# A change to a kernel

A Trainium2 kernel in raw Bass. Each change is traced through the code before it is run; then its result is given, and at the end why.

## The inputs

From the reference program:

~~~python
D_MODEL = 1024
BATCH = 1
SEQ = 512
DEPTH = 1
GRID_W = 64
CTX_LEN = 256
D_MIX = D_MODEL
GLA_WIDTH = D_MIX // 2
GLA_HEADS = 4
GLA_DV = GLA_WIDTH // GLA_HEADS
GLA_DK = GLA_DV // 2
GLA_QK = GLA_HEADS * GLA_DK
GLA_LOWRANK = 16
GLA_TAU = 16.0
GLA_CHUNK = 64
SC_WIDTH = D_MIX - GLA_WIDTH
D_FF = 2816
EPS = 1e-6
COL_K = 0
COL_V = COL_K + GLA_QK
COL_AF = COL_V + GLA_WIDTH
COL_AB = COL_AF + GLA_LOWRANK
COL_Q = COL_AB + GLA_LOWRANK
COL_OG = COL_Q + GLA_QK
COL_SB = COL_OG + GLA_WIDTH
COL_SC = COL_SB + SC_WIDTH
COL_SX = COL_SC + SC_WIDTH
D_IN = COL_SX + SC_WIDTH
POOL_WINDOWS = (2, 4, 8, 16)
N_POOL_GROUPS = len(POOL_WINDOWS)
POOL_WIDTH = D_MODEL
POOL_GROUP = POOL_WIDTH // N_POOL_GROUPS
HEAD_DIM = 64
N_Q_HEADS = D_MODEL // HEAD_DIM
N_KV_HEADS = 2
GQA_GROUP = N_Q_HEADS // N_KV_HEADS
WINDOW = 128
BLOCK = 128
ROPE_DIM = HEAD_DIM // 4
ROPE_THETA = 500000.0
Q_WIDTH = N_Q_HEADS * HEAD_DIM
KV_WIDTH = N_KV_HEADS * HEAD_DIM
CONV_WIDTH = 3
def setup_inputs(seed=0):
    out = dict(first_inputs(seed))
    for name, value in second_inputs(seed + 1).items():
        if name != "x":
            out[name + "_2"] = value
    return out
def setup_inputs(seed=0):
    import zlib
    import numpy as np
    out = dict(_drawn_inputs(seed))
    spreads = {}
    factors = {'b_af': 3.888,
     'b_ab': 5.084,
     'g_head': 3.786,
     'b_sc': 8.0,
     'b_cf': 8.0,
     'attn_norm_2': 2.886,
     'b_gate_2': 3.86,
     'q_norm_2': 8.0,
     'k_norm_2': 8.0,
     'sinks_2': 52.571,
     'conv_b_2': 5.133,
     'ffn_norm_2': 3.351}
    for name, (base, spread) in spreads.items():
        noise = np.random.default_rng([zlib.crc32(name.encode()), seed]).standard_normal(out[name].shape)
        drawn = base * np.exp(spread * noise) if base else spread * noise
        out[name] = jnp.asarray(drawn.astype(out[name].dtype))
    for name, factor in factors.items():
        out[name] = (out[name] * factor).astype(out[name].dtype)
    return out
~~~

## The kernel

This version passes the check below. Parts that the changes do not touch are left out, as marked.

~~~python
import concourse.bass as bass
from concourse import mybir
from contextlib import ExitStack
import numpy as np
F32 = mybir.dt.float32
F32R = mybir.dt.float32r
I32 = mybir.dt.int32
ALU = mybir.AluOpType
ACT = mybir.ActivationFunctionType
AX = mybir.AxisListType
P = 128
D = 1024
T = 512
TC = 256
KT = D // P
EPS = 1e-6
GH, DK, DV = 4, 64, 128
TAU = 16.0
CHUNKS = T // P
ALL_CHUNKS = (T + TC) // P
FF = 2816
FT = FF // P
GRID = 64
ROWS = T // GRID
QH, HD = 16, 64
KV = 2
# ... lines 27 to 81 left out
    same = lambda n: (i[:, None] // n) == (i[None, :] // n)
# ... lines 83 to 91 left out
class Order:
    def __init__(self, engine, semaphore):
        self.engine, self.semaphore, self.count, self.loop = engine, semaphore, 0, None
# ... lines 95 to 97 left out
    def wait(self):
        self.engine.wait_ge(self.semaphore, self.count if self.loop is None else self.loop[0] * self.loop[1] + self.count)
# ... lines 100 to 103 left out
        self.count, self.loop = self.base + self.loop[1] * self.turns, None
def build_program(nc, a, out):
# ... lines 106 to 123 left out
    small = sb("small", [P, 96])
# ... lines 125 to 134 left out
    dec = sb("dec", [P, GH, ALL_CHUNKS])
# ... lines 136 to 138 left out
    head_root, head_rinv = sb("head_root", [P, CHUNKS, GH]), sb("head_rinv", [P, CHUNKS, GH])
# ... lines 140 to 148 left out
    N = region(14, [("norm_sq", [P, 2, T], F32), ("norm_acc", [P, T], F32), ("norm_root", [P, T], F32),
                    ("norm_rinv", [P, T], F32), ("norm_t", [P, 2, T], F32)],
               [("g_e", [P, 2, T], F32), ("g_z", [P, 2, T], F32), ("g_att", [P, T], F32), ("g_qe", [P, T], F32),
# ... lines 152 to 154 left out
    M = {}
    with ExitStack() as mix1:
# ... lines 157 to 159 left out
        M |= region(44, [("ada_first", [P, 5, KT, 2 * P], F32), ("cond_wide", [P, KT, 32], F32)],
                    [("p1", [P, GH, T], F32), ("p2", [P, GH, T], F32), ("G", [P, ALL_CHUNKS, 512], F32),
                     ("SS", [P, CHUNKS, 512], F32), ("ada", [P, 2, 2, 512], F32)],
                    [("yg_hi", [P, 4, T], F32R), ("yg_lo", [P, 4, T], F32R), ("og", [P, GH, T], F32)])
        M |= region(2, [("ada_acc_0", [P, 512], F32)])
        M |= region(24, [("x_tok", [P, ALL_CHUNKS, D], F32)],
                    [("v_tok", [P, ALL_CHUNKS, 512], F32), ("B", [P, GH, T + TC], F32)],
                    [("mo", [P, KT, T], F32)])
        M |= region(8, [("ctxT", [P, KT, TC], F32)], [("k_ctx", [P, GH, TC], F32), ("s_tmp", [P, 512], F32)], [("oT", [P, GH, T], F32)])
# ... lines 169 to 184 left out
                    [("scores_sb", [P, 8, 2 * P], F32)])
        scope.pop()
    sb("region_mixers_and_ffn", [P, 96 * 256])
    norm_sq, norm_acc, norm_root, norm_rinv, norm_t, g_e, g_z, g_att, g_qe, ada_acc_1, kd, v2, pt_sb, share = N.values()
    hc_hi, hc_lo, ys_hi, ys_lo, p1, p2, yg_hi, yg_lo = (M[k] for k in (
# ... lines 190 to 195 stand in the diff
    ada_acc = (M["ada_acc_0"], ada_acc_1) * 3 + (norm_root, norm_rinv)
    pl_hi, pl_lo, y2_hi, y2_lo, ya, qkv, rinv_2, ga, squares2, qT, kT, pw, rot, scores_sb = (M[k] for k in (
        "pl_hi", "pl_lo", "y2_hi", "y2_lo", "ya", "qkv", "rinv_2", "ga", "squares2", "qT", "kT", "pw", "rot", "scores_sb"))
    ps = ctx.enter_context(nc.psum_tensor("ps", [P, 8, 512], F32))
    def const(name, n=1, rows=P):
        return cst[0:rows, CONST[name]:CONST[name] + n]
# ... lines 202 to 204 left out
    def taken(step):
        return 2 * step + 2 + (step + 1) // LV
    TURN_BANKS = [0, 1, 6, 7, 0, 1, 6, 7, 0, 1, 6, 1, 6, 1]
    PAIR_ORDER = [4, 5, 6, 7, 0, 1, 2, 3]
    PAIR_BANKS = {4: 2, 5: 2, 6: 4, 7: 4, 0: 5, 1: 2, 2: 4, 3: 1}
# ... lines 210 to 215 stand in the diff
                  ("conv_w_2_a", 0, 88, row("conv_w_2")[0:88, :]), ("conv_w_2_b", 0, 44, row("conv_w_2")[88:132, :])]
    PAR_DMAS = len(PAR_LOADS)
    sems = {}
    def S(name):
        if name not in sems:
            sems[name] = ctx.enter_context(nc.semaphore(name))
        return sems[name]
    def columns(w, first):
        return lambda i: (w[0:D, bass.ds(first + P * i, P)].rearrange("(k p) m -> p k m", p=P), KT)
    def rows(w, first, n):
# ... lines 226 to 237 left out
    PHASES = [
        ("low", 1, 1, columns(w_in, COL_AF)), ("k", 2, 1, columns(w_in, COL_K)), ("q", 2, 1, columns(w_in, COL_Q)),
        ("v", 4, 1, rows(w_in, COL_V, 2)),
        ("branch", 16, 4, [columns(w_in, c) for c in (COL_OG, COL_SB, COL_SC, COL_SX)]),
        ("out_s", 4, 1, quarters(a["w_out"], 4 * P)), ("out_g", 4, 1, quarters(a["w_out"], 0)),
        ("up", 44, 2, [columns(a["w_up"], 0), columns(a["w_up"], FF)]),
        ("down", DOWN_UNITS, 1, down_pieces(a["w_down"])),
        ("q2a", 4, 1, rows(w_in2, COL2_Q, 2)), ("q2b", 4, 1, rows(w_in2, COL2_Q + 512, 2)),
        ("kv2", 2, 1, rows(w_in2, COL2_KV, 4)),
        ("pool", 4, 1, columns(w_in2, 0)), ("gp_first", 2, 1, columns(w_in2, COL2_GP)),
        ("pool_late", 4, 1, columns(w_in2, 4 * P)), ("gp_early", EARLY - 2, 1, columns(w_in2, COL2_GP + 2 * P)),
        ("wpool", 2, 1, rows(a["w_pool_2"], 0, 4)), ("gp", 8 - EARLY, 1, columns(w_in2, COL2_GP + EARLY * P)),
# ... lines 250 to 254 left out
    FIRST, at = {}, 0
    for name, n, _, _ in PHASES:
        FIRST[name] = at
        at += n
    UNITS = at
# ... lines 260 to 263 left out
    PIECE_SLOTS, DOWN_SLOTS, DOWN_FIRST = 5, 2, 24
    ada_loaded = [S(f"ada_loaded_{s}") for s in range(PIECE_SLOTS)]
    def ada_place(n):
        if n < DOWN_FIRST:
            s = n % PIECE_SLOTS
            return (ada[:, s, :, :] if s < 2 else v_tok[:, 2 * (s - 2):2 * (s - 2) + 2, :]), ada_loaded[s], n // PIECE_SLOTS + 1
        n -= DOWN_FIRST
        s = n % DOWN_SLOTS
        return (f_acc, f_act)[s][:, :, :], ada_first_loaded[3 + s], 1 + n // DOWN_SLOTS + 1
    def load_ada(engine, n):
        chunk, k = n // 4, 2 * (n % 4)
        place, loaded, _ = ada_place(n)
        engine.dma_start(place, a["w_ada"][k * P:(k + 2) * P, 2048 + 512 * chunk:2560 + 512 * chunk]
                         .rearrange("(k p) m -> p k m", p=P)).then_inc(loaded, 16)
    def pieces_after(u):
        first = {3: 0, 4: 5, 5: 9, 6: 9, 7: 13, 8: 21, 9: DOWN_FIRST}
        return range(first[u], first[u + 1]) if u in first and u + 1 in first else ()
    def load_par_rows(engine, half):
        engine.wait_ge(S("rows_cleared"), 1)
        for name, first, n, src in PAR_LOADS[half::2]:
            r = PAR[name] + first
            engine.dma_start(par_rows[r % P:r % P + n, r // P, :], src).then_inc(S("par_loaded"), 16)
# ... lines 286 to 300 left out
    MIX_BANKS = [0, 1, 2, 3, 7, 4, 5, 6]
    KEPT = MIX_BANKS.index(7)
    HEAD_PARTS = [slice(0, QH // 2), slice(QH // 2, QH), slice(QH, NQK)]
# ... lines 304 to 327 left out
    def _(sp):
        def load_unit(u, slot, source):
            src, n = source
# ... lines 331 to 333 left out
            sp.dma_start(raw[:, slot, 0:used].rearrange("p (k m) -> p k m", k=n), src).then_inc(raw_loaded[slot], 16)
# ... lines 335 to 340 left out
        for i, n in enumerate(PAIR_ORDER):
# ... lines 342 to 347 left out
            elif i == 5:
                sp.dma_start(x_tok[:, CHUNKS:, :], a["ctx"].rearrange("(t p) d -> p t d", p=P)).then_inc(S("ctx_loaded"), 16)
            elif i == 6:
                load_unit(1, 1, columns(w_in, COL_K)(0))
        for name, n, period, source in PHASES:
# ... lines 353 to 357 left out
            if u0 + n <= FIRST["out_s"]:
                for i in range(n):
# ... lines 360 to 363 left out
                    for n_piece in pieces_after(u0 + i):
                        if n_piece >= PIECE_SLOTS:
                            sp.wait_ge(S("ada_added"), 2 * (n_piece - PIECE_SLOTS) + 2)
# ... lines 367 to 386 left out
        for n, (k0, k1, t0, t1) in enumerate(OUT_GROUPS):
            sp.wait_ge(S("result_copied"), n + 1)
            cols = slice(k0 * P, k1 * P)
# ... lines 390 to 393 left out
    def _(pool):
# ... lines 395 to 414 left out
        def residual_odd():
            for m in range(1, KT, 2):
                pool.wait_ge(S("branch_normed"), m + 1)
                pool.tensor_tensor(xT[:, m, :], xT[:, m, :], norm_t[:, 1, :], ALU.add).then_inc(S("x_ready_pool"), 1)
# ... lines 419 to 430 left out
    def _(pe):
# ... lines 432 to 437 left out
        def channels(dst, slot, hi, lo, tiles=range(KT), first=0, last=KT - 1):
# ... lines 439 to 446 left out
        def two_units(u, i, banks, before=lambda at: None):
# ... lines 448 to 469 left out
        def ada_sum(chunk):
            pe.wait_ge(S("ada_added"), 8 * chunk + 8)
# ... lines 472 to 503 left out
        def turn_inputs(ns):
            for n in ns:
# ... lines 506 to 515 left out
                for r in range(4):
                    if n < 8:
                        src = x_tok[:, r, n * P:(n + 1) * P]
                    elif n < 10:
                        if r == 3:
                            continue
                        src = par_rows[:, 3 * (n - 8) + r, :]
                    else:
                        k = 2 * (n - 10) + r // 2
                        src = x_tok[:, CHUNKS + r % 2, k * P:(k + 1) * P]
# ... lines 526 to 613 left out
        pe.wait_ge(S("gate_min"), ALL_CHUNKS)
        for i in range(4):
            u = FIRST["v"] + i
            wait_unit(u)
            for kk in range(2):
                k = 2 * i + kk
                for t in range(ALL_CHUNKS):
                    if i == kk == 0 and t in (0, 4):
                        pe.wait_ge(S("proj_copied"), 4 if t == 0 else 12)
                    hi, lo, tt = (h_hi, h_lo, t) if t < CHUNKS else (hc_hi, hc_lo, t - CHUNKS)
# ... lines 624 to 630 left out
        def branch(tile, part):
            n, half = part // 2, part % 2
            u = FIRST["branch"] + 4 * tile + n
            if half == 0:
# ... lines 635 to 637 left out
                elif n == 0:
                    pe.wait_ge(S("sums_copied"), ALL_CHUNKS)
# ... lines 640 to 654 left out
        def states(n, c):
# ... lines 656 to 658 left out
            keys = (g_qe, g_att)[n % 2]
# ... lines 660 to 665 left out
        pe.wait_ge(S("v_copied"), ALL_CHUNKS)
        turn_keys(0)
        for n, c in enumerate(STATE_ORDER):
            if n + 1 < ALL_CHUNKS:
# ... lines 670 to 672 left out
        def level(c, n):
# ... lines 674 to 679 left out
            else:
                pe.wait_ge(S("state_read"), ALL_CHUNKS)
            for h in range(GH):
                for bank, at, half_at in ((4, 0, 1), (5, DK, 0)):
                    zh = z[at:at + DK, h, :]
# ... lines 685 to 687 left out
        def diagonal(c):
            if c >= 1:
                pe.wait_ge(S("head_scaled"), c)
            for h in range(GH):
                mm = nc.tensor.matmul(ps[:, 6, h * P:(h + 1) * P], p2[0:DK, h, c * P:(c + 1) * P],
                                      p1[0:DK, h, c * P:(c + 1) * P], start=True, stop=True)
# ... lines 694 to 705 stand in the diff
            for h in range(GH):
                mm = nc.tensor.matmul(ps[:, 6, h:h + 1], c_sc[:, h * P:(h + 1) * P], const("head_mean"), start=True, stop=True)
            mm.then_inc(S("o_ss"), 1)
        def head_spread(c):
            pe.wait_ge(S("o_inverted"), c + 1)
# ... lines 711 to 714 left out
        def out_tile(name, m, hi, lo, ready):
# ... lines 716 to 719 left out
            for k in range(4):
                if m == 0:
                    pe.wait_ge(S("y_ready"), ready + k + 1)
                at = k * 256 + (m % 2) * P
                mm = triple(ps[:, MIX_BANKS[m], :], w_hi[:, u % 2, at:at + P], w_lo[:, u % 2, at:at + P],
# ... lines 725 to 729 left out
        for c in range(CHUNKS):
            for n in range(LV):
                level(c, n)
                if c < CHUNKS - 1:
                    branch(c + 1, n)
                elif n >= 2:
                    if n == 2:
                        pe.wait_ge(S("branch_act"), 2 * CHUNKS)
                        pe.wait_ge(S("branch_dve"), 3 * CHUNKS)
# ... lines 739 to 745 left out
            if c < CHUNKS - 1:
# ... lines 747 to 749 left out
        head_sums(CHUNKS - 1)
        out_tile("out_s", 6, ys_hi, ys_lo, 0)
        head_spread(CHUNKS - 1)
        pe.wait_ge(S("head_scaled"), CHUNKS)
# ... lines 754 to 760 left out
        def ffn(i, up, down, modulation, between):
            base, f = FT * i, FIRST[up]
# ... lines 763 to 782 left out
            g = FIRST[down]
# ... lines 784 to 804 left out
        def token_units(name, n_k, width, bank, first_wait, after=lambda i: None):
# ... lines 806 to 838 left out
        def turn_heads(n):
# ... lines 840 to 843 left out
            for r in range(4):
                src = qkv[:, n // 2, (4 * (n % 2) + r) * P:(4 * (n % 2) + r + 1) * P] if n < 8 else \
# ... lines 846 to 870 left out
        for i in range(2):
            u = FIRST["wpool"] + i
            wait_unit(u)
            for n in range(4):
# ... lines 875 to 878 left out
                for kk in range(2):
                    at = ((g % 2) * 2 + kk) * 256 + m * P
# ... lines 881 to 885 left out
        def scores(s):
# ... lines 887 to 892 left out
            for i in range(4):
                h = 4 * g + i
                rows = slice((h % 2) * HD, (h % 2) * HD + HD)
                dst = ps[:, 2 + i % 2, (i // 2) * 256 + (0 if n else P):(i // 2) * 256 + 256]
# ... lines 897 to 899 left out
        def turn_probs(s):
# ... lines 901 to 906 left out
            for i in range(4):
                if i == 2 and s >= 2 and s % 2 == 0:
                    pe.wait_ge(S("share_copied"), s // 2)
                for half in halves(n):
                    at = (i % 2) * 256 + half * P
# ... lines 912 to 915 left out
        def weigh(s):
# ... lines 917 to 920 left out
            at = (2 * g % 4) * P
# ... lines 922 to 990 left out
    def _(act):
        order = Order(act, S("scalar_order"))
        def activate(*args, **kw):
            return nc.scalar.activation(*args, **kw)
        act.dma_start(cst[:, 0:P], a["consts"][:, 0:P]).then_inc(S("consts_loaded"), 16)
        act.dma_start(cst[:, P:], a["consts"][:, P:]).then_inc(S("consts_loaded"), 16)
        def square(k, m, src, wait, n=T):
            wait(m)
            acc, buffers = squares_of(k)
            dst = buffers[:, m % 2, 0:n]
# ... lines 1001 to 1007 left out
            elif m == 0:
                if k >= 2:
                    act.wait_ge(S("norm_ss"), k)
                dst = acc[:, 0:n]
            elif m >= 3:
                act.wait_ge(S("norm_added"), added(k, m - 2))
            activate(dst, src(m), ACT.Square).then_inc(S("norm_squared"), 1)
        def load_sqrt(i):
            activate(small[:, 82 + i:83 + i], const("one"), ACT.Sqrt).then_inc(S("sqrt_loaded"), 1)
# ... lines 1017 to 1022 left out
        def shifted(i, m, dst, shift, n=T):
            act.wait_ge(S("norm_scaled"), KT * i + m + 1)
            activate(dst[:, m, :], normed(m)[:, 0:n], ACT.Identity, bias=shift(m)).then_inc(S("h_hi_ready"), 1)
# ... lines 1026 to 1068 left out
        def copy_k(j):
            act.wait_ge(S("units_done"), FIRST["k"] + j + 1)
            bank = 2 - 2 * j
            for i in range(2):
                activate(p2[0:DK, 2 * j + i, :], ps[i * DK:(i + 1) * DK, bank, :], ACT.Copy).then_inc(S("proj_copied"), 1)
                activate(k_ctx[0:DK, 2 * j + i, :], ps[i * DK:(i + 1) * DK, bank + 1, 0:TC], ACT.Copy).then_inc(S("proj_copied"), 1)
# ... lines 1075 to 1088 left out
        act.wait_ge(S("gate_abs"), ALL_CHUNKS)
        for f, kw in ((ACT.Exp, {"scale": -1.0}), (ACT.Ln, {"bias": const("one")})):
            for i in range(2):
                ins = activate(G[:, 3 * i:3 * i + 3, :], G[:, 3 * i:3 * i + 3, :], f, **kw)
                if f == ACT.Exp:
                    order.done(ins)
                else:
                    ins.then_inc(S("gate_log"), 1)
# ... lines 1097 to 1102 left out
        for j in range(2):
            act.wait_ge(S("units_done"), FIRST["q"] + j + 1)
            for i in range(2):
                activate(p1[0:DK, 2 * j + i, :], ps[i * DK:(i + 1) * DK, 6 + j, :], ACT.Copy, scale=DK ** -0.5)\
                    .then_inc(S("proj_copied"), 1)
        act.wait_ge(S("gate_done"), 2)
        def key_decay(n):
            act.wait_ge(S("ke_offset"), n + 1)
            e = g_e[:, n % 2, :]
            activate(e, e, ACT.Exp, scale=-1.0 / TAU).then_inc(S("ke_decay"), 1)
        for n in range(ALL_CHUNKS):
# ... lines 1114 to 1116 left out
                key_decay(1)
        act.wait_ge(S("units_done"), FIRST["v"] + 4)
        act.wait_ge(S("ada_added"), 2 * DOWN_FIRST)
        for c in range(ALL_CHUNKS):
            activate(v_tok[:, c, :], ps[:, 2 + c, :], ACT.Copy).then_inc(S("v_copied"), 1)
        for n in range(ALL_CHUNKS):
# ... lines 1123 to 1130 stand in the diff
            activate((g_qe, g_att)[n % 2][:, :], ps[:, 4 + 3 * (n % 2), :], ACT.Copy).then_inc(S("ket_copied"), 1)
        def exp_level(step):
            if step >= LV * CHUNKS:
                return
            act.wait_ge(S("offset_ready"), step + 1)
            e = g_e[:, step % 2, :].rearrange("p (g s t) -> p g s t", s=2, t=LEVELS[step % LV])
# ... lines 1137 to 1139 left out
            activate(decay[:, :, 1, :], e[:, :, 1, :], ACT.Exp, scale=const("sign")).then_inc(S("e_ready"), 1)
            activate(decay[:, :, 0, :], e[:, :, 0, :], ACT.Exp, scale=const("nsign")).then_inc(S("e_ready"), 1)
        def query_decay(c):
            if c == 0:
                act.wait_ge(S("state_mm"), ALL_CHUNKS)
            else:
                act.wait_ge(S("outputs_mm"), c)
            activate(g_qe[:, :].rearrange("p (h t) -> p h t", h=GH), B[:, :, c * P:(c + 1) * P], ACT.Exp,
                     scale=1.0 / TAU).then_inc(S("qe_decay"), 1)
        def branch_in(i):
            u = FIRST["branch"] + 4 * i
            act.wait_ge(S("units_done"), u + 1)
            activate(og[:, i, :], ps[:, 0, :], ACT.Tanh, scale=0.5).then_inc(S("branch_act"), 1)
# ... lines 1153 to 1158 left out
        def branch_center(i):
# ... lines 1160 to 1162 left out
            activate(c_acc[:, :], c_p[:, :], ACT.Identity, scale=column("w_sc", 4 + i), bias=column("b_sc", i))\
# ... lines 1164 to 1171 left out
        def head_square(c):
            act.wait_ge(S("o_copied"), c + 1)
            act.wait_ge(S("branch_dve"), 3 * min(c + 1, CHUNKS - 1) + 1)
            if c == CHUNKS - 1:
# ... lines 1176 to 1182 left out
        for c in range(CHUNKS):
# ... lines 1184 to 1198 left out
        copy_output(CHUNKS - 1)
        head_square(CHUNKS - 1)
        head_roots(CHUNKS - 1)
# ... lines 1202 to 1210 left out
        def copy_rinv(k, dst):
            act.wait_ge(S("rinv_spread"), {2: 1, 5: 2, 6: 3}[k])
            activate(dst, ps[:, stat_bank(k), :], ACT.Copy).then_inc(S("rinv_ready"), 1)
# ... lines 1214 to 1223 left out
        def ffn_pair(i, up, j, s, n):
            if i == 0:
                act.wait_ge(S("units_done"), j * 2 + (FIRST[up] + 1))
# ... lines 1227 to 1229 left out
            activate(f_acc[:, s, :], ps[:, 2 * s, :] if i == 0 else norm_t[:, s, :], ACT.Identity,
                     scale=column("w_cf_a", j + 4 * FT) if i == 0 else column("conv_w_2_b", j),
# ... lines 1232 to 1243 left out
        def ffn(i, up):
            with act.Fori(0, FT // 2) as turn:
                activate(small[:, 84 + i:85 + i], const("one"), ACT.Silu).then_inc(S("silu_loaded"), 1)
# ... lines 1247 to 1250 left out
        for n in range(DOWN_FIRST, ADA_PIECES):
            if n >= DOWN_FIRST + DOWN_SLOTS:
                act.wait_ge(S("ada_added"), 2 * (n - DOWN_SLOTS) + 2)
# ... lines 1254 to 1256 left out
        activate(trig[:, 5, :], trig[:, 3, :], ACT.Sin, scale=-1.0, bias=const("half_pi")).then_inc(S("sines_ready"), 1)
        load_sqrt(0)
        post_squares(4, lambda m: act.wait_ge(*down_ready("down", m)), mo2, lambda m: (m + 7) % 8)
        for m in range(KT):
            act.wait_ge(*x_done(1, m))
            activate(h_hi[:, m, :], xT[:, m, :], ACT.Copy, scale=column("attn_norm_2", m)).then_inc(S("h_hi_ready"), 1)
        for m in range(KT):
            square(5, m, lambda m: xT[:, m, :], lambda m: act.wait_ge(*x_done(1, m)))
        def head_squares(i):
            cols = HEAD_PARTS[i]
            cols = slice(cols.start * HD, cols.stop * HD)
            for t in range(BLOCKS):
                act.wait_ge(S("qkv_copied"), 4 * i + t + 1 if i < 2 else 2 * t + 9)
                activate(squares2[:, t, cols], qkv[:, t, cols], ACT.Square).then_inc(S("qk_squared"), 1)
        def head_part_roots(i):
            act.wait_ge(S("qk_summed"), i + 1)
            act.wait_ge(S("head_eps_ready"), 1)
            for t in range(BLOCKS):
                v = small[:, t * NQK + HEAD_PARTS[i].start:t * NQK + HEAD_PARTS[i].stop]
                activate(v, v, ACT.Sqrt, bias=head_eps[:, t:t + 1], scale=1.0 / HD).then_inc(S("qk_rooted"), 1)
        for n, (name, cols) in enumerate((("q2a", slice(0, 512)), ("q2b", slice(512, 1024)))):
            act.wait_ge(S("units_done"), FIRST[name] + 4)
            for t in range(BLOCKS):
                activate(qkv[:, t, cols], ps[:, 4 * n + t, :], ACT.Copy).then_inc(S("qkv_copied"), 1)
# ... lines 1281 to 1287 left out
        for t in range(BLOCKS):
            activate(qkv[:, t, 1024:1152], ps[:, t, 0:P], ACT.Copy).then_inc(S("qkv_copied"), 1)
            activate(v2[:, t, :], ps[:, t, P:2 * P], ACT.Copy, scale=token_rinv[:, 5, t:t + 1]).then_inc(S("qkv_copied"), 1)
# ... lines 1291 to 1296 left out
        def gate(s):
            act.wait_ge(S("gate_scaled"), s + 1)
            activate(ga[:, s % 8, :], ga[:, s % 8, :], ACT.Tanh, scale=0.5, bias=half_gate_bias[:, s:s + 1]).then_inc(S("gate_tanh"), 1)
# ... lines 1300 to 1331 left out
        def probs(s):
# ... lines 1333 to 1335 left out
            for i in range(4):
                t = scores_sb[:, (s % 2) * 4 + i, keys]
                activate(t, t, ACT.Exp, bias=stat(s, 1)[:, i:i + 1], accum_out=stat(s, 2)[:, i:i + 1]).then_inc(S("probs_ready"), 1)
            if s % 2:
                act.wait_ge(S("sink_offset"), s // 2 + 1)
                part = att_stat[:, n % 2, 3, 8 * (s // 2 % 2):8 * (s // 2 % 2) + 8]
                activate(part, part, ACT.Exp).then_inc(S("sink_part"), 1)
# ... lines 1343 to 1373 left out
        for m in range(KT):
            act.wait_ge(*x_done(2, m))
            activate(h_hi[:, m, :], xT[:, m, :], ACT.Copy, scale=column("ffn_norm_2", m)).then_inc(S("h_hi_ready"), 1)
# ... lines 1377 to 1386 left out
    def _(dve):
        order = Order(dve, S("vector_order"))
        vec = nc.vector
        vec.memset(cond_wide[:, :, :], 0.0).then_inc(S("cond_cleared"), 1)
        vec.memset(par_rows[:, :, :], 0.0).then_inc(S("rows_cleared"), 1)
        vec.memset(small[:, 80:81], 0.0).then_inc(S("f_hi_ready"), 2)
        vec.memset(small[:, 81:82], 0.0).then_inc(S("f_ready"), 2)
        def turned_out(n):
            dve.wait_ge(S("turned"), n + 1)
            bank = TURN_BANKS[n]
            if n < 8:
                dst, src = xT[:, n, :], ps[:, bank, :]
            else:
                dst, src = par[:, 3 * (n - 8) * P:3 * (n - 7) * P], ps[:, bank, 0:3 * P]
            vec.tensor_copy(dst, src).then_inc(S("turned_out"), 1)
# ... lines 1402 to 1406 left out
        def add_square(k, m, n):
# ... lines 1408 to 1411 left out
            vec.tensor_tensor(acc[:, 0:n], acc[:, 0:n], buffers[:, m % 2, 0:n], ALU.add).then_inc(S("norm_added"), 1)
# ... lines 1413 to 1425 left out
        def low_part(i, m, hi, lo, shift, n=T):
# ... lines 1427 to 1429 left out
            vec.scalar_tensor_tensor(lo[:, m, :], normed(m)[:, 0:n], shift(m), hi[:, m, :].bitcast(F32),
                                     ALU.add, ALU.subtract).then_inc(S("h_ready"), 1)
        def modulated(k, i, src, scale, shift, hi, lo, n=T):
# ... lines 1433 to 1452 left out
        for i in range(2):
            ins = vec.scalar_tensor_tensor(scale_in[:, i, :], mod[:, 8:16, i], 1.0, column("g_pre_mix", 0, KT), ALU.add, ALU.mult)
            if i == 0:
                order.done(ins)
        ins.then_inc(S("mod_ready"), 1)
# ... lines 1458 to 1462 left out
        for m in range(KT):
            if m % 2 == 0:
                dve.wait_ge(S("ada_turned"), m // 2 + 2)
                add_bias(slice(m, m + 2), ROW_BANKS[2 + m // 2]).then_inc(S("shift_ready"), 1)
# ... lines 1467 to 1474 left out
        gate_min = B[:, :, :].rearrange("p h t -> p (h t)").rearrange("p (c n) -> p c n", c=ALL_CHUNKS)
        def ada_piece(n):
            place, loaded, turns = ada_place(n)
            dve.wait_ge(loaded, 16 * turns)
            chunk = n // 4
            acc = ada_acc[chunk][:, :]
            if n % 4 == 0 and 2 <= chunk < 6:
                dve.wait_ge(S("ada_out"), chunk - 1)
            for kk in range(2):
                k = 2 * (n % 4) + kk
                w, s = place[:, kk, :], cond[:, k, 0:1]
                if k == 0:
                    ins = vec.tensor_scalar(acc, w, s, None, ALU.mult)
                else:
                    dve.wait_ge(S("ada_added"), 2 * n + kk)
                    ins = vec.scalar_tensor_tensor(acc, w, s, acc, ALU.mult, ALU.add)
                ins.then_inc(S("ada_added"), 1)
        def late_bias(chunks, bank):
            dve.wait_ge(S("ada_out"), chunks.stop)
            cols = slice(4 * chunks.start, 4 * chunks.stop)
            order.done(vec.tensor_tensor(mod[:, 16 + cols.start:16 + cols.stop, 0], ps[:, bank, cols],
                                         column("b_ada", 16 + cols.start, cols.stop - cols.start), ALU.add))
            order.wait()
        def late_modulation():
            late_bias(slice(0, 6), 1)
            order.done(vec.tensor_tensor(gate_out[:, 0, :], mod[:, 16:24, 0], column("g_post_mix", 0, KT), ALU.mult))
            vec.scalar_tensor_tensor(scale_in[:, 2, :], mod[:, 32:40, 0], 1.0, column("g_pre_ffn", 0, KT), ALU.add, ALU.mult)\
                .then_inc(S("mod_ready"), 1)
        def ffn_gate():
            late_bias(slice(6, 8), 0)
            order.done(vec.tensor_tensor(gate_out[:, 1, :], mod[:, 40:48, 0], column("g_post_ffn", 0, KT), ALU.mult))
            order.wait()
        for c in range(ALL_CHUNKS):
# ... lines 1508 to 1511 left out
        vec.tensor_copy(p1[DK:P, :, :], p2[0:DK, :, :]).then_inc(S("p_copied"), 1)
        vec.tensor_copy(k_ctx[DK:P, :, :], k_ctx[0:DK, :, :]).then_inc(S("p_copied"), 1)
# ... lines 1514 to 1516 left out
        dve.wait_ge(S("gate_min"), ALL_CHUNKS)
        for i in range(2):
            dve.wait_ge(S("gate_log"), i + 1)
            cs = slice(3 * i, 3 * i + 3)
            vec.tensor_tensor(G[:, cs, :], gate_min[:, cs, :], G[:, cs, :], ALU.subtract).then_inc(S("gate_done"), 1)
        dve.wait_ge(S("proj_copied"), 12)
        vec.tensor_copy(p2[DK:P, :, :], p1[0:DK, :, :]).then_inc(S("p_copied"), 1)
        Bc = B[:, :, :].rearrange("p h (c t) -> p h c t", t=P)
        def ends(cs):
            order.done(vec.tensor_copy(dec[0:DK, :, cs], Bc[0:DK, :, cs, P - 1]))
            order.done(vec.tensor_copy(dec[DK:P, :, cs], Bc[DK:P, :, cs, 0]))
            order.wait()
        def ke_offset(n, c):
            if n >= 2:
                dve.wait_ge(S("ke_ready"), n - 1)
            vec.tensor_tensor(g_e[:, n % 2, :].rearrange("p (h t) -> p h t", h=GH), Bc[:, :, c, :],
                              dec[:, :, c:c + 1].broadcast_to([P, GH, P]), ALU.subtract).then_inc(S("ke_offset"), 1)
        def ke(n, c):
# ... lines 1535 to 1538 left out
            if c >= CHUNKS:
                ins = vec.tensor_tensor(z, e, k_ctx[:, :, (c - CHUNKS) * P:(c - CHUNKS + 1) * P], ALU.mult)
            else:
                vec.tensor_tensor(z[0:DK], e[0:DK], p2[0:DK, :, c * P:(c + 1) * P], ALU.mult)
                ins = vec.tensor_tensor(z[DK:P], e[DK:P], p1[DK:P, :, c * P:(c + 1) * P], ALU.mult)
            ins.then_inc(S("ke_ready"), 1)
# ... lines 1545 to 1551 stand in the diff
            ins.then_inc(S("state_read"), 1)
        for n in range(10, EARLY_KEYS):
            ada_piece(n)
        dve.wait_ge(S("p_copied"), 3)
        dve.wait_ge(S("sums_copied"), 2)
        ends(slice(CHUNKS, ALL_CHUNKS))
        ke_offset(0, STATE_ORDER[0])
        ke_offset(1, STATE_ORDER[1])
        ada_piece(EARLY_KEYS)
        ke(0, STATE_ORDER[0])
        ke(1, STATE_ORDER[1])
        for n in range(EARLY_KEYS + 1, DOWN_FIRST):
            ada_piece(n)
# ... lines 1565 to 1570 stand in the diff
            if n >= 2:
                ke(n, c)
            if n >= 1:
                keep_state(n - 1, STATE_ORDER[n - 1])
        keep_state(ALL_CHUNKS - 1, STATE_ORDER[-1])
        def view(t, c, n):
# ... lines 1577 to 1579 left out
        def offset(step):
            if step >= LV * CHUNKS:
# ... lines 1582 to 1590 left out
        def decayed(step):
            c, n = step // LV, step % LV
            dve.wait_ge(S("e_ready"), 2 * step + 2)
            for side, src in ((1, p1), (0, p2)):
                vec.tensor_tensor(flat(g_z[:, step % 2, :], n)[:, :, :, side, :], flat(ps[:, 7, :], n)[:, :, :, side, :],
                                  view(src, c, n)[:, :, :, side, :], ALU.mult).then_inc(S("z_ready"), 1)
        def take(step):
# ... lines 1598 to 1604 left out
            for bank, side in ((4, 1), (5, 0)):
                dst = flat(g_att[:, :], n)[:, :, :, side, :]
                src = ps[:, bank, 0:256].rearrange("p (h b t) -> p h b t", h=GH, t=half)
                if n == 0:
                    ins = vec.tensor_copy(dst, src)
                else:
                    m = masks[:, n - 1, :].rearrange("p (b s t) -> p b s t", s=2, t=half)[:, :, side, :]
                    ins = vec.copy_predicated(dst, m.unsqueeze(1).broadcast_to([P, GH, P // (2 * half), half]), src)
                ins.then_inc(S("att_taken"), 1)
            if n == LV - 1:
                dve.wait_ge(S("diag_mm"), c + 1)
                dve.wait_ge(S("att_taken"), taken(step) - 1)
                vec.copy_predicated(g_att[:, :].rearrange("p (h t) -> p h t", h=GH),
                                    masks[:, 6, :].unsqueeze(1).broadcast_to([P, GH, P]),
                                    ps[:, 6, :].rearrange("p (h t) -> p h t", h=GH)).then_inc(S("att_taken"), 1)
# ... lines 1620 to 1627 stand in the diff
            vec.tensor_tensor(c_p[:, :], c_sc[:, :], ps[:, 3, :], ALU.mult).then_inc(S("branch_dve"), 1)
            vec.scalar_tensor_tensor(og[:, i, :], og[:, i, :], 1.0, ps[:, 0, :], ALU.add, ALU.mult).then_inc(S("branch_dve"), 1)
        def branch_taps(i):
            dve.wait_ge(S("conv_center"), i + 1)
            acc, p = (t[:, :].rearrange("p (r c) -> p r c", c=GRID) for t in (c_acc, c_p))
            for tap, dst, src in ((0, acc[:, :, 1:], p[:, :, :-1]), (2, acc[:, :, :-1], p[:, :, 1:])):
                order.done(vec.scalar_tensor_tensor(dst, src, column("w_sc", 4 * tap + i), dst, ALU.mult, ALU.add))
# ... lines 1635 to 1647 left out
        def head_gate(last):
            tok = slice(T - P, T) if last else slice(0, T - P)
            dve.wait_ge(S("head_scaled"), CHUNKS if last else CHUNKS - 1)
            if not last:
                dve.wait_ge(S("branch_dve"), 3 * CHUNKS)
            vec.tensor_tensor(oT[:, :, tok], oT[:, :, tok], og[:, :, tok], ALU.mult).then_inc(S("head_gated"), 1)
        dve.wait_ge(S("state_read"), ALL_CHUNKS)
# ... lines 1655 to 1673 stand in the diff
                step = LV * c + n
                if step:
                    decayed(step)
                offset(step + 2)
                if step >= 1:
# ... lines 1679 to 1691 left out
                if c == 0 and 2 <= n < 2 + CHUNKS:
                    if n > 2:
                        dve.wait_ge(S("states_done"), n - 2)
                    advance_states(n - 2)
                if n == 5 and c == CHUNKS - 1:
                    head_gate(False)
        take(LV * CHUNKS - 1)
        head_invert(CHUNKS - 1)
        head_scale(CHUNKS - 1)
# ... lines 1701 to 1704 left out
        def gated_residual(k, r, gate, mo_tile, hs):
# ... lines 1706 to 1709 left out
            for m in range(KT + 1):
                if m < KT:
                    if m >= 2:
                        dve.wait_ge(*x_done(r, m - 2))
                    src = mo_tile if m == KEPT else ps[:, MIX_BANKS[m], :]
                    vec.scalar_tensor_tensor(norm_t[:, m % 2, :], src, gate_out[:, gate, m:m + 1], norm_rinv[:, :],
                                             ALU.mult, ALU.mult).then_inc(S("branch_normed"), 1)
                if m % 2:
                    dve.wait_ge(S("branch_normed"), KT * r + m)
                    vec.tensor_tensor(xT[:, m - 1, :], xT[:, m - 1, :], norm_t[:, (m - 1) % 2, :], ALU.add)\
# ... lines 1720 to 1726 left out
        def ffn_pair(i, up, j, s, n):
            acc = f_acc[:, s, :]
            if i == 1:
                for half, dst in ((0, norm_t[:, s, :]), (1, norm_sq[:, s, :])):
                    dve.wait_ge(S("units_done"), j * 2 + (FIRST[up] + 1 + half))
                    vec.tensor_tensor(dst, ps[:, 2 * s + half, :], norm_rinv[:, :], ALU.mult).then_inc(S("up_scaled"), 1)
            dve.wait_ge(S("centered"), n + 1)
            if i == 0:
# ... lines 1735 to 1737 left out
                for dr, dc in taps:
                    cut = lambda d, n: (slice(max(0, 1 - d), n - max(0, d - 1)), slice(max(0, d - 1), n - max(0, 1 - d)))
# ... lines 1740 to 1742 left out
                    ins = vec.scalar_tensor_tensor(a2[:, ro, co], u[:, ri, ci], w, a2[:, ro, co], ALU.mult, ALU.add)
                    if (dr, dc) != taps[-1]:
                        order.done(ins)
                        order.wait()
                ins.then_inc(S("taps_done"), 1)
            else:
                for src, dst, first, sem in ((norm_t, acc, 0, "taps_done"), (norm_sq, f_act[:, s, :], FT, None)):
                    if first:
                        dve.wait_ge(S("centered_val"), n + 1 - FT)
                    for tap, d in ((1, 1), (0, 2)):
                        ins = vec.scalar_tensor_tensor(dst[:, d:], src[:, s, 0:T - d], column("conv_w_2_a", j + (tap * 2 * FT + first)),
                                                       dst[:, d:], ALU.mult, ALU.add)
                        if tap == 0 and sem:
                            ins.then_inc(S(sem), 1)
                        else:
                            order.done(ins)
                            order.wait()
            dve.wait_ge(S("silu_done"), n + 1)
            if i == 0:
                dve.wait_ge(S("units_done"), j * 2 + (FIRST[up] + 2))
# ... lines 1763 to 1807 left out
        for m in range(KT):
# ... lines 1809 to 1814 left out
            vec.tensor_tensor(xT[:, m, :], xT[:, m, :], norm_t[:, m % 2, :], ALU.add).then_inc(S("x_ready"), 1)
# ... lines 1816 to 1821 left out
        def head_part(i):
# ... lines 1823 to 1827 left out
            vec.tensor_reduce(stat, heads(squares2[:, :, :])[:, :, hs, :], AX.X, ALU.add).then_inc(S("qk_summed"), 1)
# ... lines 1829 to 1843 left out
            vec.tensor_tensor(x2, x2, r1, ALU.add).then_inc(S("qk_ready"), 1)
# ... lines 1845 to 1847 left out
        for t in range(BLOCKS):
            kh = qkv[:, t, 1024:1152].rearrange("p (h e) -> p h e", e=HD)
            for i in range(2):
                ins = vec.tensor_copy(kd[:, t, :].rearrange("p (h i e) -> p h i e", h=KV, i=2)[:, :, i, :], kh)
        ins.then_inc(S("kd_ready"), 1)
# ... lines 1853 to 1895 left out
        def maxima(s):
# ... lines 1897 to 1902 left out
            for i in range(4):
                h = 4 * g + i
                at = (i // 2) * 256
                vec.tensor_tensor_reduce(scores_sb[:, (s % 2) * 4 + i, keys], ps[:, 2 + i % 2, at + keys.start:at + 256],
                                         cst[:, CONST["band"] + keys.start:CONST["band"] + 256], 1.0, sinks[:, h:h + 1],
                                         ALU.add, ALU.max, stat[:, 0, h:h + 1]).then_inc(S("scores_taken"), 1)
# ... lines 1909 to 1911 left out
            if g % 2:
                dve.wait_ge(S("max_negated"), s + 1)
                hs = slice(4 * g - 4, 4 * g + 4)
                vec.tensor_tensor(stat[:, 3, hs], sinks[:, hs], stat[:, 1, hs], ALU.add).then_inc(S("sink_offset"), 1)
# ... lines 1916 to 1928 left out
        def pool_gated(k):
            dve.wait_ge(S("gate_tanh"), k + 1)
            vec.scalar_tensor_tensor(ya[:, k, :], ga[:, k, :], 1.0, ya[:, k, :], ALU.add, ALU.mult).then_inc(S("pool_gated"), 1)
# ... lines 1932 to 1935 left out
        for s in range(STEPS):
# ... lines 1937 to 1954 left out
            if s == STEPS - 2:
                order.wait()
                dve.wait_ge(S("o_scaled"), 2 * BLOCKS - 1)
                attention_gated(slice(0, 4), slice(2 * P, T)).then_inc(S("y2_sum"), 1)
# ... lines 1959 to 1969 left out
        attention_gated(slice(4, KT), slice(3 * P, T)).then_inc(S("y2_sum"), 1)
        for k in range(4, KT):
            y2_low(k)
        for m in range(KT):
            dve.wait_ge(S("units_done"), FIRST["out2"] + m + 1)
            vec.tensor_tensor(xT[:, m, :], xT[:, m, :], ps[:, m, :], ALU.add).then_inc(S("x_ready"), 1)
# ... lines 1976 to 1981 left out
        for m in range(KT):
            dve.wait_ge(*down_ready("down2", m))
            vec.tensor_tensor(xT[:, m, :], xT[:, m, :], ps[:, (m + 7) % 8, :], ALU.add).then_inc(S("final_ready"), 1)
# ... lines 1985 to 2004 left out
~~~

## The check

Each version is built for the chip and then run in the instruction-level simulator with its race detector on. The run must end, and the outputs must be finite and agree with the reference within bounds. A version can fail by a data race, a semaphore race, a deadlock, NaN or inf, wrong values, a read of memory that it has not written, or a refusal by the build. The simulator fills memory that was never written with NaN and refuses most reads of bytes that still belong to an earlier tile.

## Change 1, to the kernel above

~~~diff
--- before.py
+++ after.py
@@ -190,6 +190,7 @@
         "hc_hi", "hc_lo", "ys_hi", "ys_lo", "p1", "p2", "yg_hi", "yg_lo"))
     x_tok, v_tok, B, mo, G, og, SS, ctxT, k_ctx, s_tmp, oT, ada = (M[k] for k in (
         "x_tok", "v_tok", "B", "mo", "G", "og", "SS", "ctxT", "k_ctx", "s_tmp", "oT", "ada"))
+    q_up, q_down = ada[:, 0, 0, :], ada[:, 0, 1, :]
     ada_first, cond_wide = M["ada_first"], M["cond_wide"]
     par_rows, cond_rows, al, gw, c_sc, c_p, c_acc = (M[k] for k in ("par_rows", "cond_rows", "al", "gw", "c_sc", "c_p", "c_acc"))
     f_hi, f_lo, f_acc, f_act = (M[k] for k in ("f_hi", "f_lo", "f_acc", "f_act"))
@@ -210,6 +211,8 @@
     ROW_PARTS = [(2, 0, 512), (4, 0, 512), (5, 0, 256), (2, 256, 512), (4, 0, 256), (1, 256, 512)]
     ROW_BANKS = [3, 3, 5, 3, 4, 1]
     STATE_ORDER = [CHUNKS, CHUNKS + 1, 0, 1, 2, 3]
+    DECAY_PARTS = [(slice(0, DK), 0, CHUNKS + 1, 1), (slice(0, DK), 1, 0, CHUNKS - 1)]
+    DECAY_PARTS += [(slice(DK, P), n, CHUNKS - n, 1) for n in range(CHUNKS)]
     row = lambda name: a[name].rearrange("(r p) -> r p", p=P)
     PAR_LOADS = [(n, 0, c, row(n)) for n, c in PAR_ROWS if n and n[:-2] not in ("w_cf", "conv_w_2") and n not in ("c", "c_ctx")]
     PAR_LOADS += [("w_cf_a", 0, 110, row("w_cf")[0:110, :]), ("w_cf_b", 0, 88, row("w_cf")[110:198, :]),
@@ -694,12 +697,14 @@
             mm.then_inc(S("diag_mm"), 1)
         def outputs(c):
             pe.wait_ge(S("att_taken"), taken(LV * c + LV - 1))
+            pe.wait_ge(S("query_cleared"), 2)
             pe.wait_ge(S("qe_ready"), 2 * (c + 1))
             pe.wait_ge(S("states_done"), CHUNKS)
             for h in range(GH):
                 cols = slice(h * P, (h + 1) * P)
                 nc.tensor.matmul(ps[:, 6, cols], v_tok[:, c, cols], g_att[:, cols], start=True, stop=False)
-                mm = nc.tensor.matmul(ps[:, 6, cols], SS[:, c, cols], g_qe[:, cols], start=False, stop=True)
+                nc.tensor.matmul(ps[:, 6, cols], SS[:, c, cols], q_up[:, cols], start=False, stop=False)
+                mm = nc.tensor.matmul(ps[:, 6, cols], SS[:, CHUNKS - 1 - c, cols], q_down[:, cols], start=False, stop=True)
             mm.then_inc(S("outputs_mm"), 1)
         def head_sums(c):
             pe.wait_ge(S("o_squared"), c + 1)
@@ -1123,8 +1128,10 @@
             if n >= 2:
                 key_decay(n)
             if n == ALL_CHUNKS - 1:
-                activate(small[:, 0:GH * ALL_CHUNKS].rearrange("p (h c) -> p h c", h=GH), dec[:, :, :], ACT.Exp,
-                         scale=1.0 / TAU).then_inc(S("decay_ready"), 1)
+                decays = small[:, 0:GH * CHUNKS].rearrange("p (h n) -> p h n", h=GH)
+                for rows, at, chunk, count in DECAY_PARTS:
+                    activate(decays[rows, :, at:at + count], dec[rows, :, chunk:chunk + count], ACT.Exp,
+                             scale=1.0 / TAU).then_inc(S("decay_ready"), 1)
             act.wait_ge(S("ke_turned"), n + 1)
             if n >= 2:
                 act.wait_ge(S("state_mm"), n - 1)
@@ -1545,7 +1552,7 @@
         def keep_state(n, c):
             dve.wait_ge(S("state_mm"), n + 1)
             fwd = {4: s_tmp[0:DK, :], 5: SS[0:DK, 0, :], 0: SS[0:DK, 1, :], 1: SS[0:DK, 2, :], 2: SS[0:DK, 3, :]}
-            bwd = {5: s_tmp[DK:P, :], 4: SS[DK:P, 3, :], 3: SS[DK:P, 2, :], 2: SS[DK:P, 1, :], 1: SS[DK:P, 0, :]}
+            bwd = {5: s_tmp[DK:P, :], 4: SS[DK:P, 0, :], 3: SS[DK:P, 1, :], 2: SS[DK:P, 2, :], 1: SS[DK:P, 3, :]}
             todo = ([(fwd[c], ps[0:DK, 5, :])] if c in fwd else []) + ([(bwd[c], ps[DK:P, 5, :])] if c in bwd else [])
             for dst, src in todo:
                 ins = vec.tensor_copy(dst, src)
@@ -1565,6 +1572,9 @@
         dve.wait_ge(S("sums_copied"), ALL_CHUNKS)
         ends(slice(0, CHUNKS))
         late_modulation()
+        dve.wait_ge(S("ada_added"), 2 * DOWN_FIRST)
+        vec.memset(q_up[DK:P, :], 0.0).then_inc(S("query_cleared"), 1)
+        vec.memset(q_down[0:DK, :], 0.0).then_inc(S("query_cleared"), 1)
         for n, c in enumerate(STATE_ORDER):
             if 2 <= n + 1 < ALL_CHUNKS:
                 ke_offset(n + 1, STATE_ORDER[n + 1])
@@ -1620,8 +1630,9 @@
         def query_decayed(c):
             dve.wait_ge(S("qe_decay"), c + 1)
             q = g_qe[:, :].rearrange("p (h t) -> p h t", h=GH)
-            vec.tensor_tensor(q[0:DK], q[0:DK], p1[0:DK, :, c * P:(c + 1) * P], ALU.mult).then_inc(S("qe_ready"), 1)
-            vec.tensor_tensor(q[DK:P], q[DK:P], p2[DK:P, :, c * P:(c + 1) * P], ALU.mult).then_inc(S("qe_ready"), 1)
+            for dst, rows, src in ((q_up, slice(0, DK), p1), (q_down, slice(DK, P), p2)):
+                vec.tensor_tensor(dst[rows, :].rearrange("p (h t) -> p h t", h=GH), q[rows], src[rows, :, c * P:(c + 1) * P],
+                                  ALU.mult).then_inc(S("qe_ready"), 1)
         def branch_product(i):
             dve.wait_ge(S("branch_act"), 2 * i + 2)
             dve.wait_ge(S("units_done"), FIRST["branch"] + 4 * i + 4)
@@ -1655,19 +1666,14 @@
         offset(0)
         offset(1)
         decayed(0)
-        dve.wait_ge(S("decay_ready"), 1)
-        def advance(rows, dst, src, c):
+        dve.wait_ge(S("decay_ready"), len(DECAY_PARTS))
+        def advance_states(n):
+            before = s_tmp[:, :] if n == 0 else SS[:, n - 1, :]
             for h in range(GH):
                 cols = slice(h * P, (h + 1) * P)
-                yield vec.scalar_tensor_tensor(dst[rows, cols], src[rows, cols],
-                                               small[rows, h * ALL_CHUNKS + c:h * ALL_CHUNKS + c + 1],
-                                               dst[rows, cols], ALU.mult, ALU.add)
-        up, down = slice(0, DK), slice(DK, P)
-        def advance_states(n):
-            steps = list(advance(up, SS[:, n, :], s_tmp if n == 0 else SS[:, n - 1, :], CHUNKS + 1 if n == 0 else n - 1))
-            m = CHUNKS - 1 - n
-            steps += advance(down, SS[:, m, :], s_tmp if n == 0 else SS[:, m + 1, :], CHUNKS if n == 0 else m + 1)
-            steps[-1].then_inc(S("states_done"), 1)
+                ins = vec.scalar_tensor_tensor(SS[:, n, cols], before[:, cols], small[:, h * CHUNKS + n:h * CHUNKS + n + 1],
+                                               SS[:, n, cols], ALU.mult, ALU.add)
+            ins.then_inc(S("states_done"), 1)
         dve.wait_ge(S("masks_loaded"), 16)
         for c in range(CHUNKS):
             for n in range(LV):
~~~

### Trace

1. Hunks in order.
- H1: new names `q_up`, `q_down` = `ada[:, 0, 0, :]`, `ada[:, 0, 1, :]`, each [128, 512] F32, which is piece slot 0 of `ada`.
- H2: `DECAY_PARTS`, six entries.
- H3: `outputs` gains a wait on `query_cleared` >= 2 and now has three matmuls per head into `ps[:, 6, cols]`, the last two reading `q_up`, `q_down`, `SS[:, c]` and `SS[:, 3-c]`.
- H4: ScalarE issues six Exp instructions from `dec` into `small[:, 0:16]`, each incrementing `decay_ready`.
- H5: the `bwd` targets in `SS[DK:P]` are reversed.
- H6: VectorE waits `ada_added` >= 48, then two memsets, each incrementing `query_cleared`.
- H7: `query_decayed` writes `q_up[0:DK]` and `q_down[DK:P]` rather than `g_qe` in place.
- H8: `decay_ready` wait becomes 6; `advance_states` works on 128 partitions, four instructions per step.

2. Lifetime of `ada` slot 0. `ada` is listed in the same group as `p1, p2, G, SS`: 8+8+12+8+8 = 44, the region size, so it overlaps none of them. `ada_place`: `s = n % 5` for n < 24, so slot 0 holds pieces 0, 5, 10, 15, 20. Pieces from 24 go to `f_acc, f_act`. Could a DMA or a read of piece 20 overlap the memsets? `ada_piece(20)` waits `loaded >= 16*5`, reads the slot and raises `ada_added` to 42. The new wait for 48 covers pieces 0 to 23, all issued earlier on VectorE by `range(EARLY_KEYS + 1, DOWN_FIRST)`, so it is reachable and places the memsets after the last load and the last read. ScalarE's existing wait is also for `2 * DOWN_FIRST`, the same count.

3. Later alias. The third group puts `yg_hi` at 0-8 KiB, `yg_lo` at 8-16 and `og` at 16-24. `ada` sits at 36-44 KiB by listed order, so `og`, written during the chunk loop, does not reach `q_up`. The body of `region` is left out. Regions of the FFN and second layer are also left out; those phases follow `head_scaled >= CHUNKS`, downstream of `outputs(3)`.

4. Who writes the new names. `q_up[DK:P]` and `q_down[0:DK]`: memsets. `q_up[0:DK]` and `q_down[DK:P]`: `query_decayed(c)`. All 128 partitions of both are written. TensorE waits `query_cleared >= 2` and `qe_ready >= 2(c+1)`; two increments per chunk remain, giving 2, 4, 6, 8. No unwritten read.

5. Rewrite of `q_up` at chunk c+1 against `outputs(c)` reading it. `query_decayed(c+1)` waits `qe_decay >= c+2`; `query_decay(c+1)` on ScalarE waits `outputs_mm >= c+1`, raised by the last matmul of `outputs(c)`. The Trainium skill, "TensorE: Matmul & The Clock Gate", states that matmuls start and end in program order, so that increment covers all twelve. Closed.

6. New hazard on `g_qe`: ScalarE's `query_decay(c+1)` overwrites it while VectorE of chunk c reads it? Chain: VectorE reads increment `qe_ready` on completion, `outputs(c)` waits for 2(c+1), raises `outputs_mm`, ScalarE waits for it. Ordered for c = 0, 1, 2.

7. Decay table. `decays[p, h, n]` is column `h*4 + n`, matching `small[:, h * CHUNKS + n]`.
- Upper rows: n=0 takes chunk 5; n=1..3 take chunks 0..2. Old code: `CHUNKS + 1 if n == 0 else n - 1`. Same.
- Lower rows: n takes chunk 4-n = 4, 3, 2, 1. Old code: n=0 chunk 4; otherwise m+1 = 4-n = 3, 2, 1. Same.
All 16 columns are written on both halves, by disjoint instructions. Shapes are [64, 4, 1] or [64, 4, 3] on both sides, start partitions 0 and 64. The chunks read are a subset of the old read of `dec` at the same program point, after `key_decay(5)`, so its `ke_offset` wait still precedes them. Six increments, wait for 6.

8. Backward state layout. New slot j = old slot 3-j: chunk 4 went to old 3, now 0; chunk 3 old 2, now 1; chunk 2 old 1, now 2; chunk 1 old 0, now 3. Old step n updated old slot 3-n from `s_tmp` or old slot 4-n; in new numbering slot n from slot n-1, which is `before`. Every `SS` slot has both halves written: upper by chunks 5, 0, 1, 2, lower by 4, 3, 2, 1; `s_tmp` upper by 4, lower by 5. The increment rides on `ins`, as before; `todo` keeps its length per chunk.

9. `advance_states` ordering. n = 2..5 of chunk 0 call steps 0..3. Step 0 follows `state_read >= ALL_CHUNKS` and `decay_ready >= 6`. Step k > 0 waits `states_done >= k`, raised by the last instruction of step k-1. That increment covers the three earlier head instructions only through the VectorE queue, which the Trainium skill, "PSUM — Partial Sum Buffer", calls strict FIFO; the increment fires on completion of the last. Within a step the four instructions touch disjoint `cols`. All operands, pointer scalar included, start at partition 0, so no mismatch of start partitions. `states_done` reaches 4 as TensorE requires.

10. Matmul arithmetic. For chunk c: `SS[:, c]` against `q_up` contributes only rows 0:64, the forward state. `SS[:, 3-c]` against `q_down` contributes rows 64:128, new slot 3-c = old slot c. c=0 uses slots 0 and 3, c=2 uses 2 and 1, c=3 uses 3 and 0. The zero halves multiply finite states, so no NaN arises. The sum equals the old single matmul up to fp32 ordering.

11. PSUM flags. Per head: start, middle, stop into 128 columns of bank 6. The same page says a first matmul clears the written-bits of the whole bank, not data; head h completes its three matmuls before head h+1 starts, so no open group is cleared. Operands are F32 SBUF [128, 128], legal for TensorE.

12. Neighbours of the memsets. Before them `late_modulation` touches `mod`, `gate_out`, `scale_in`; after them `ke_offset` touches `g_e`. No shared bytes. The memset of `q_up[DK:P]` and the later write of `q_up[0:DK]` are on disjoint partitions. In H7 both inputs start at the same partition (0, then 64), as does the output. `query_cleared` is one more semaphore; the total cannot be counted from the printed lines. No SBUF is added. Removed waits: none; `decay_ready` only changed its value.

13. Weighing. Counts, indices and orderings agree at every printed place, and no new wait forms a cycle: the memsets depend only on earlier VectorE work. The riskiest new access is the memset into `ada` slot 0 after DMA loads and VectorE reads, closed by `dve.wait_ge(S("ada_added"), 2 * DOWN_FIRST)`. The forecast is a pass.

Verdict before the run: it passes the check (chance of passing: 85 in 100).

### Result

The version passed the check.

## Why change 1 passed

A near version failed with a data race:

~~~text
PsumBankConflict: PSUM bank conflict (core 0): PE WRITE(ps) and the earlier PE WRITE(ps) both use PSUM bank 6, partitions 0-31, and nothing orders them: the earlier instruction is PE instruction #863 and engine PE is only synchronized with PE instructions through #837. PSUM collision: two Tensor Engine matmuls from different row tiles (stationary operands at SBUF partitions 0 and 64, tiling mode 64x128) write the same PSUM bank quadrant (partitions 0-127 and 0-127) without ordering. The PE array runs different row tiles of one tiling mode concurrently; on trn2 this is NRT error 1004 (PSUM_COLLISION) at 4 or more fp32 columns per matmul and silently wrong sums at 1-2 columns.
[cut]
~~~

From that version to this one:

~~~diff
--- before.py
+++ after.py
@@ -191,4 +191,5 @@
     x_tok, v_tok, B, mo, G, og, SS, ctxT, k_ctx, s_tmp, oT, ada = (M[k] for k in (
         "x_tok", "v_tok", "B", "mo", "G", "og", "SS", "ctxT", "k_ctx", "s_tmp", "oT", "ada"))
+    q_up, q_down = ada[:, 0, 0, :], ada[:, 0, 1, :]
     ada_first, cond_wide = M["ada_first"], M["cond_wide"]
     par_rows, cond_rows, al, gw, c_sc, c_p, c_acc = (M[k] for k in ("par_rows", "cond_rows", "al", "gw", "c_sc", "c_p", "c_acc"))
@@ -697,4 +698,5 @@
         def outputs(c):
             pe.wait_ge(S("att_taken"), taken(LV * c + LV - 1))
+            pe.wait_ge(S("query_cleared"), 2)
             pe.wait_ge(S("qe_ready"), 2 * (c + 1))
             pe.wait_ge(S("states_done"), CHUNKS)
@@ -702,6 +704,6 @@
                 cols = slice(h * P, (h + 1) * P)
                 nc.tensor.matmul(ps[:, 6, cols], v_tok[:, c, cols], g_att[:, cols], start=True, stop=False)
-                nc.tensor.matmul(ps[:, 6, cols], SS[0:DK, c, cols], g_qe[0:DK, cols], start=False, stop=False)
-                mm = nc.tensor.matmul(ps[:, 6, cols], SS[DK:P, CHUNKS - 1 - c, cols], g_qe[DK:P, cols], start=False, stop=True)
+                nc.tensor.matmul(ps[:, 6, cols], SS[:, c, cols], q_up[:, cols], start=False, stop=False)
+                mm = nc.tensor.matmul(ps[:, 6, cols], SS[:, CHUNKS - 1 - c, cols], q_down[:, cols], start=False, stop=True)
             mm.then_inc(S("outputs_mm"), 1)
         def head_sums(c):
@@ -1571,4 +1573,7 @@
         ends(slice(0, CHUNKS))
         late_modulation()
+        dve.wait_ge(S("ada_added"), 2 * DOWN_FIRST)
+        vec.memset(q_up[DK:P, :], 0.0).then_inc(S("query_cleared"), 1)
+        vec.memset(q_down[0:DK, :], 0.0).then_inc(S("query_cleared"), 1)
         for n, c in enumerate(STATE_ORDER):
             if 2 <= n + 1 < ALL_CHUNKS:
@@ -1626,6 +1631,7 @@
             dve.wait_ge(S("qe_decay"), c + 1)
             q = g_qe[:, :].rearrange("p (h t) -> p h t", h=GH)
-            vec.tensor_tensor(q[0:DK], q[0:DK], p1[0:DK, :, c * P:(c + 1) * P], ALU.mult).then_inc(S("qe_ready"), 1)
-            vec.tensor_tensor(q[DK:P], q[DK:P], p2[DK:P, :, c * P:(c + 1) * P], ALU.mult).then_inc(S("qe_ready"), 1)
+            for dst, rows, src in ((q_up, slice(0, DK), p1), (q_down, slice(DK, P), p2)):
+                vec.tensor_tensor(dst[rows, :].rearrange("p (h t) -> p h t", h=GH), q[rows], src[rows, :, c * P:(c + 1) * P],
+                                  ALU.mult).then_inc(S("qe_ready"), 1)
         def branch_product(i):
             dve.wait_ge(S("branch_act"), 2 * i + 2)
~~~

The weak place is the state term in `outputs`: each chunk now needs the upper half of `SS[:, c]` and the lower half of `SS[:, CHUNKS - 1 - c]`. The near version took them as two 64-row matmuls, `SS[0:DK, c, cols]` and `SS[DK:P, CHUNKS - 1 - c, cols]`, back to back into `ps[:, 6, cols]` with no wait. The message reports stationary operands at partitions 0 and 64, tiling mode 64x128, bank 6. In `outputs` only this pair fits, and no other matmul differs in the version that passed.

The rule is in the message and in the Trainium skill, "PSUM — Partial Sum Buffer", which agree: different row tiles may not write one bank at once. The result is error 1004 from 4 fp32 columns up, and these matmuls write 128. Program order does not help, since row tiles overlap in time.

The passing version uses `SS[:, c, cols]` with `q_up` and `SS[:, CHUNKS - 1 - c, cols]` with `q_down`. Both span all 128 rows, so there is no second row tile. The memsets of `q_up[DK:P, :]` and `q_down[0:DK, :]` cancel the unwanted halves. `ada_added >= 2 * DOWN_FIRST` (48) puts them after the slot's last read, and `query_cleared >= 2` puts them before TensorE's first read. The split matmuls in `level`, at rows 0 and `DK`, go to separate banks 4 and 5. Behaviour on the chip: not run.

The trace in hindsight. Steps 10 and 11 decided it: zero halves, and operands of [128, 128]. The trace never tested the row-tile rule that those shapes satisfy, and step 13 ranked the memset as riskiest instead.

Step 2 is false in "all issued earlier on VectorE by `range(EARLY_KEYS + 1, DOWN_FIRST)`": that loop issues only pieces `EARLY_KEYS + 1` to 23. Pieces 10 to `EARLY_KEYS` come just before it, and 0 to 9 are not printed. The count of 48 holds.

Steps 2 and 3 rested on the left-out `region` body and later phases. Step 9 took a FIFO queue as completion order, which the cited page does not state for VectorE. The pass settles the aliasing doubt for the simulator only.

To carry over. When a change splits a matmul's contraction into partition halves that accumulate into one PSUM bank, check the start partitions of the stationary operands, not only of consecutive ones: different row tiles of one tiling mode may not write the same bank quadrant without a wait or an explicit drain between them. Full 128-row operands with a zeroed half avoid this, provided the zeroing is ordered after the buffer's last use and before the first matmul.
